# A change to a kernel

A Trainium2 kernel in Tile. Each change is traced through the code before it is run; then its result is given, and at the end why.

## The inputs

From the reference program:

~~~python
D_MODEL = 1024
BATCH = 1
SEQ = 2048
DEPTH = 1
CHUNK = 64
MIX_WIDTH = D_MODEL
RET_WIDTH = MIX_WIDTH // 2
RWKV_WIDTH = MIX_WIDTH - RET_WIDTH
RET_HEADS = 4
RET_HEAD_DIM = RET_WIDTH // RET_HEADS
RWKV_HEAD_DIM = 64
RWKV_HEADS = RWKV_WIDTH // RWKV_HEAD_DIM
DECAY_LORA = 64
AAA_LORA = 64
GATE_LORA = 128
RWKV_COLS = 3 * RWKV_WIDTH + DECAY_LORA + AAA_LORA + GATE_LORA
IN_COLS = 4 * RET_WIDTH + RWKV_COLS
N_GROUPS = 4
EXPERTS_PER_GROUP = 8
N_EXPERTS = N_GROUPS * EXPERTS_PER_GROUP
TOP_K = 2
D_EXPERT = 512
MOE_BLOCK = 128
ROPE_BASE = 10000.0
NORM_EPS = 1e-6
RET_GN_EPS = 1e-5
RWKV_GN_EPS = 64e-5
kernel_name = 'hymba_retnet_rwkv7_hiermoe_block'
_drawn_inputs = setup_inputs
def setup_inputs(seed: int = 0) -> dict:
    key = jax.random.key(seed)
    ks = jax.random.split(key, 24)
    L, D = DEPTH, D_MODEL
    nrm = lambda k, shape, s: jax.random.normal(k, shape, jnp.float32) * s
    return {
        'x': nrm(ks[0], (BATCH, SEQ, D), 1.0),
        'norm1_gain': 1.0 + nrm(ks[1], (L, D), 0.02),
        'w_in': nrm(ks[2], (L, D, IN_COLS), D ** -0.5),
        'ret_gn_gain': 1.0 + nrm(ks[3], (L, RET_WIDTH), 0.02),
        'rwkv_mu': jax.random.uniform(ks[4], (L, RWKV_COLS), jnp.float32),
        'rwkv_w0': nrm(ks[5], (L, RWKV_WIDTH), 0.5) + 0.5,
        'rwkv_w_up': nrm(ks[6], (L, DECAY_LORA, RWKV_WIDTH), 0.5 * DECAY_LORA ** -0.5),
        'rwkv_a0': nrm(ks[7], (L, RWKV_WIDTH), 0.5),
        'rwkv_a_up': nrm(ks[8], (L, AAA_LORA, RWKV_WIDTH), 0.5 * AAA_LORA ** -0.5),
        'rwkv_g_up': nrm(ks[9], (L, GATE_LORA, RWKV_WIDTH), GATE_LORA ** -0.5),
        'rwkv_k_k': 0.85 + nrm(ks[10], (L, RWKV_WIDTH), 0.05),
        'rwkv_k_a': 1.0 + nrm(ks[11], (L, RWKV_WIDTH), 0.05),
        'rwkv_r_k': nrm(ks[12], (L, RWKV_HEADS, RWKV_HEAD_DIM), 0.1),
        'rwkv_gn_gain': 1.0 + nrm(ks[13], (L, RWKV_WIDTH), 0.02),
        'w_out': nrm(ks[14], (L, MIX_WIDTH, D), MIX_WIDTH ** -0.5),
        'norm2_gain': 1.0 + nrm(ks[15], (L, D), 0.02),
        'w_route_group': nrm(ks[16], (L, D, N_GROUPS), D ** -0.5),
        'b_route_group': nrm(ks[17], (L, N_GROUPS), 0.01),
        'w_route_expert': nrm(ks[18], (L, D, N_EXPERTS), D ** -0.5),
        'b_route_expert': nrm(ks[19], (L, N_EXPERTS), 0.01),
        'w_gate': nrm(ks[20], (L, N_EXPERTS, D, D_EXPERT), D ** -0.5),
        'w_up': nrm(ks[21], (L, N_EXPERTS, D, D_EXPERT), D ** -0.5),
        'w_down': nrm(ks[22], (L, N_EXPERTS, D_EXPERT, D), D_EXPERT ** -0.5),
        'final_norm_gain': 1.0 + nrm(ks[23], (D,), 0.02),
    }
def setup_inputs(seed=0):
    import zlib
    import numpy as np
    out = dict(_drawn_inputs(seed))
    spreads = {}
    factors = {'ret_gn_gain': 13.111,
     'rwkv_k_k': 24.046,
     'rwkv_gn_gain': 14.589,
     'b_route_group': 24.42,
     'b_route_expert': 14.198,
     'final_norm_gain': 8.472,
     'norm2_gain': 4.261}
    for name, (base, spread) in spreads.items():
        noise = np.random.default_rng([zlib.crc32(name.encode()), seed]).standard_normal(out[name].shape)
        drawn = base * np.exp(spread * noise) if base else spread * noise
        out[name] = __import__('jax').numpy.asarray(drawn.astype(out[name].dtype))
    for name, factor in factors.items():
        out[name] = (out[name] * factor).astype(out[name].dtype)
    return out
~~~

## The kernel

This version passes the check below. Parts that the changes do not touch are left out, as marked.

~~~python
import math
from contextlib import ExitStack
import numpy as np
import concourse.bass as bass
import concourse.tile as tile
from concourse import mybir
F32 = mybir.dt.float32
F32R = mybir.dt.float32r
BF16 = mybir.dt.bfloat16
I32 = mybir.dt.int32
AF = mybir.ActivationFunctionType
ALU = mybir.AluOpType
AX = mybir.AxisListType
PSUM = bass.MemoryType.PSUM
DRAM = bass.MemoryType.DRAM
S = 2048
TS = 2176
D = 1024
G = 512
NG = S // G
SG = 256
C0 = math.exp(-0.5)
PRI, PRW, PRF, PRC, PRO = 9000, 6000, 6000, 7000, 0
PB = (2,) * 7 + (1, 1)
HL2 = 2
HLD = {2: 4}
FB = (3, 3, 3, 3, 2, 1, 1)
NRAW, NSP = 7, ((2, 1, 1), (2, 1, 1), (2, 1, 1))
SPLITS = ("av ap av vp", "av ap av av", "av ap av vp")
PRP, PRQ, PRN, PRA, PRM, PRT = 3000, 9000, 8, 6, 0, 0
RSC = 128.0 ** -0.5
PC = {"mu": (0, 14), "w0": (14, 4), "a0": (18, 4), "k_k": (22, 4), "k_a": (26, 4), "r_k": (30, 4),
      "gn": (34, 4), "rgn": (38, 4)}
CC = {}
def _const_blob():
    p = np.arange(128)
    parts = []
    def add(name, a):
        a = np.asarray(a, np.float32).reshape(128, -1)
        off = sum(x.shape[1] for x in parts)
        CC[name] = (off, a.shape[1])
        parts.append(a)
    same = (p[:, None] // 64 == p[None, :] // 64).astype(np.float32)
# ... lines 44 to 46 left out
    s, t = p[:, None] % 64, p[None, :] % 64
    add("maskp", np.where(p[None, :] < 64, s < t, s <= t))
    g = 1.0 - np.exp2(-5.0 - np.arange(4, dtype=np.float64))
    lg = np.log(g)
# ... lines 51 to 63 left out
def _xident():
    xi = np.zeros((4, 32, 8, 32), np.float32)
    for q in range(4):
        for r in range(8):
            xi[q, :, r, 4 * r + q] = 1.0
    return xi.reshape(128, 8, 32)
# ... lines 70 to 72 left out
    def add(name, a):
        a = np.asarray(a, np.float32)
        off[name] = (sum(x.shape[1] for x in parts), a.shape[1])
        parts.append(a)
# ... lines 77 to 80 left out
    row = lambda a: np.broadcast_to(np.asarray(a, np.float32)[None], (128, len(a)))
# ... lines 82 to 86 left out
def _rope_tables():
    half = 64
    inv = np.float32(10000.0) ** (-(np.arange(half, dtype=np.float32)) / np.float32(half))
    inv = (10000.0 ** (-np.arange(half, dtype=np.float64) / half)).astype(np.float32)
    ang = (np.arange(S, dtype=np.float32)[None, :] * inv[:, None]).astype(np.float32)
    c, s = np.cos(ang.astype(np.float64)), np.sin(ang.astype(np.float64))
    return (np.concatenate([c, c], 0).astype(np.float32), np.concatenate([s, -s], 0).astype(np.float32))
def build(tc, A, out, dbg=None, phases=3):
    nc = tc.nc
    V, SC, GP, PE, SY = nc.vector, nc.scalar, nc.gpsimd, nc.tensor, nc.sync
    es = ExitStack()
    dram = es.enter_context(tc.tile_pool(name="dram", bufs=1, space=DRAM))
    pf_d = dram.tile([14, 128, S], F32, name="pf_d")
    mx_d = dram.tile([8, 128, S], F32, name="mx_d")
    h_d = dram.tile([S, D], F32, name="h_d")
    xt_d = dram.tile([S, D], F32, name="xt_d")
    yb_d = dram.tile([2 * S, D], F32, name="yb_d")
    tab_d = dram.tile([32 * TS, 1], F32, name="tab_d")
    nl_d = dram.tile([16, 32, 32, 32], F32, name="nl_d")
    xl_d = dram.tile([16, 32, 32, 32], F32, name="xl_d")
    def mk(lab):
        if dbg is not None:
            dbg.setdefault("marks", []).append((lab, int(nc.get_next_instruction_name()[2:])))
    def mm(o, l, r, start=True, stop=True):
        PE.matmul(o, l, r, start=start, stop=stop)
    def rsqrt(pool, v, n, tag):
        y = pool.tile([128, n], F32, name=f"rs_y{n}", tag=f"rsy{n}")
        t = pool.tile([128, n], F32, name=f"rs_t{n}", tag=f"rst{n}")
        hx = pool.tile([128, n], F32, name=f"rs_h{n}", tag=f"rsh{n}")
        V.tensor_scalar(y.bitcast(I32), v.bitcast(I32), 1, None, op0=ALU.arith_shift_right)
        V.tensor_scalar(y.bitcast(I32), y.bitcast(I32), -1.0, float(0x5F3759DF), op0=ALU.mult, op1=ALU.add)
        V.tensor_scalar(hx, v, -0.5, None, op0=ALU.mult)
        for _ in range(3):
            V.tensor_tensor(t, y, y, op=ALU.mult)
            V.tensor_tensor(t, t, hx, op=ALU.mult)
            V.scalar_tensor_tensor(y, t, 1.5, y, op0=ALU.add, op1=ALU.mult)
        return y
    def split_w(hl, raw):
        SC.copy(hl[:, 0], raw)
        V.tensor_tensor(hl[:, 1], raw, hl[:, 0].bitcast(F32), op=ALU.subtract)
    def split_ps(ps, dst_h, dst_l):
        SC.copy(dst_h, ps)
        V.tensor_tensor(dst_l, ps, dst_h.bitcast(F32), op=ALU.subtract)
    rw, ga = ExitStack(), ExitStack()
    def opener(stack, side):
        return lambda n, b, **kw: stack.enter_context(tc.tile_pool(name=n, bufs=b, side=side, reuse_waits="tile", **kw))
    lp, gp = opener(rw, "left"), opener(ga, "right")
    tr, rp, sm, cp = lp("tr", 8), lp("rp", 1), lp("sm", 2), lp("cp", 1)
    pb, pr, py, pz = lp("pb", 2, space=PSUM), lp("pr", 1, space=PSUM), lp("py", 1, space=PSUM), lp("pz", 1, space=PSUM)
    gc, xp, ntp = gp("gc", 1), gp("xp", 4), gp("ntp", 1)
    wh, wr, ev, rk, rc = gp("wh", 3), gp("wr", 4), gp("ev", 3), gp("rk", 2), gp("rc", 4)
    pj, pkb = gp("pj", 2, space=PSUM), gp("pk", 1, space=PSUM)
    if True:
        cst = cp.tile([128, CST.shape[1]], F32, name="cst")
        SY.dma_start(cst, A["cst"])
        csg = gc.tile([128, CSG.shape[1]], F32, name="csg")
        SY.dma_start(csg, A["csg"])
        def cc(n, t=cst):
            o, w = CC[n]
            return t[:, o:o + w]
        ident, blk2, sel2, maskp = cc("ident"), cc("blk2"), cc("sel2"), cc("maskp")
        scanm, dmask, qdec, kdec = cc("scanm"), cc("dmask", csg), cc("qdec", csg), cc("kdec", csg)
        pcol = cp.tile([128, 42], F32, name="pcol")
        SY.dma_start(pcol, A["pcol"])
        def pcl(n, i):
            o, _ = PC[n]
            return pcol[:, o + i:o + i + 1]
        def pcr(n):
            o, w = PC[n]
            return pcol[:, o:o + w]
        pd = cp.tile([128, 14 + 4 * 4], F32, name="pd")
# ... lines 158 to 163 left out
        hrg = cp.tile([128, 4], F32, name="hrg")
        V.tensor_scalar(hrg, pcr("rgn"), 0.5, None, op0=ALU.mult)
        hrk = cp.tile([128, 4], F32, name="hrk")
        V.tensor_scalar(hrk, pcr("r_k"), 0.5, None, op0=ALU.mult)
        lw = cp.tile([128, 2, 512], F32, name="lw")
# ... lines 169 to 171 left out
        g1c = cp.tile([128, 8], F32, name="g1c")
        SY.dma_start(g1c, A["g1c"])
        prevc = cp.tile([128, 14], F32, name="prevc")
        V.memset(prevc, 0.0)
        epsn = cp.tile([128, 1], F32, name="epsn")
        V.memset(epsn, 1e-6)
        sbd = cp.tile([128, 4, 128], F32, name="sbd")
        V.memset(sbd, 0.0)
        srt = gc.tile([128, 4, 128], F32, name="srt")
        V.memset(srt, 0.0)
        inv_ = [cp.tile([128, 4, 2, 128], F32, name=f"inv{i}") for i in range(2)]
        for b_ in inv_:
            GP.memset(b_, 0.0)
        mbd = cp.tile([128, 4, 128], F32, name="mbd")
        GP.memset(mbd, 0.0)
        wbd = cp.tile([128, 4, 128], F32, name="wbd")
        GP.memset(wbd, 0.0)
        def soon():
            return tc.high_priority(offset=PRI)
        def wchunk(src):
            raw = wr.tile([128, 512], F32, name="wraw")
            SY.dma_start(raw, src)
            hl = wh.tile([128, 2, 512], F32R, name="whl")
            with soon():
                SC.copy(hl[:, 0], raw)
                V.tensor_tensor(hl[:, 1], raw, hl[:, 0].bitcast(F32), op=ALU.subtract)
            return hl
        def gemm_fm(i, nT):
            ps = pj.tile([128, 512], F32, name="pj")
            for kh in range(2):
                hl = wchunk(A["win"][i, :, kh * 512:(kh + 1) * 512])
                for k in range(4):
                    wa, wb = (hl[:, z, k * 128:(k + 1) * 128] for z in range(2))
                    n = nT[kh * 4 + k]
                    mm(ps, wa, n[:, 0], kh + k == 0, False)
                    mm(ps, wa, n[:, 1], False, False)
                    mm(ps, wb, n[:, 0], False, kh == 1 and k == 3)
            return ps
        def gemm_v(i, nT):
            ps = [pj.tile([128, 2, 256], F32, name="pj") for _ in range(2)]
            for kh in range(4):
                hl = wchunk(A["wv"][i, kh // 2, :, (kh % 2) * 512:(kh % 2 + 1) * 512])
                for q in range(2):
                    for z in range(2):
                        sl = slice((q * 2 + z) * 128, (q * 2 + z + 1) * 128)
                        for k in range(2):
                            wa, wb = (hl[:, y, k * 256:(k + 1) * 256] for y in range(2))
                            n = nT[kh * 2 + k]
                            mm(ps[q][:, z], n[:, 0, sl], wa, z + k + kh == 0, False)
                            mm(ps[q][:, z], n[:, 1, sl], wa, False, False)
                            mm(ps[q][:, z], n[:, 0, sl], wb, False, z == 1 and k == 1 and kh == 3)
            return ps
        XN = {}
        def norm_a(g):
            xs = []
            ss = sm.tile([128, 4], F32, name="ss1")
            for tt in range(4):
                r0 = g * G + tt * 128
                xt = xp.tile([128, D], F32, name="xt")
                SY.dma_start(xt, A["x"][r0:r0 + 128, :])
                sq = ev.tile([128, 512], F32, name="ev").bitcast(BF16)
# ... lines 233 to 239 left out
        def norm_b(g):
            xs, nT = XN.pop(g), []
            for k in range(8):
                ps = pj.tile([128, 512], F32, name="pj")
                for tt in range(4):
                    PE.transpose(ps[:, tt * 128:(tt + 1) * 128], xs[tt][:, k * 128:(k + 1) * 128], ident)
                n = ntp.tile([128, 2, 512], F32R, name=f"nT{k}")
# ... lines 247 to 252 left out
        def rwkv_proj(g, nT):
            for ti in (12, 13, 4, 5, 6, 7, 0, 1, 2, 3, 8, 9, 10, 11):
                ps = gemm_fm(12 + ti, nT)
                fo = ev.tile([128, 512], F32, name="ev")
# ... lines 257 to 264 left out
                elif ti == 13:
                    SC.activation(fo, fo, AF.Tanh, scale=0.5)
                    GP.tensor_scalar(fo, fo, 0.5, 0.5, op0=ALU.mult, op1=ALU.add)
                SY.dma_start(pf_d[ti, :, g * G:(g + 1) * G], fo)
        def head_center(y, nh, hd, eps, sq):
            y3 = y.rearrange("p (h d) -> p h d", h=nh)
            s1 = sm.tile([128, nh], F32, name=f"hs{nh}", tag=f"hs{nh}")
            V.tensor_reduce(s1, y3, axis=AX.X, op=ALU.add)
            V.tensor_scalar(s1, s1, -1.0 / hd, None, op0=ALU.mult)
            GP.tensor_tensor(y3, y3, s1[:, :, None].to_broadcast([128, nh, hd]), op=ALU.add)
            SC.activation(sq, y, AF.Square)
            v1 = sm.tile([128, nh], F32, name=f"hv{nh}", tag=f"hv{nh}")
            V.tensor_reduce(v1, sq.rearrange("p (h d) -> p h d", h=nh), axis=AX.X, op=ALU.add)
            V.tensor_scalar(v1, v1, 1.0 / hd, eps, op0=ALU.mult, op1=ALU.add)
            rs = rsqrt(sm, v1, nh, "hn")
            GP.tensor_tensor(y3, y3, rs[:, :, None].to_broadcast([128, nh, hd]), op=ALU.mult)
        ST, FN = {}, {}
        def rwkv_prep(u):
            t0 = u * 128
            mk(f'prep{u}')
            ar = rp.tile([128, 4, 2, 128], F32, name="ar", bufs=2)
            pt = rp.tile([128, 4, 2, 2, 128], F32, name="pt", bufs=2)
            bkt = rp.tile([128, 2, 512], F32, name="bkt", bufs=2)
            uv = rp.tile([128, 2, 512], F32, name="uv", bufs=2)
            bon = rp.tile([128, 4, 128], F32, name="bon", bufs=3)
            wc = rp.tile([128, 4, 2], F32, name="wc", bufs=2)
            def tmp(tag="tr", **kw):
                return tr.tile([128, 512], F32, name=tag, tag=tag, **kw)
            f3 = lambda x: x.rearrange("p (f t) -> p f t", f=4)
            c8 = lambda x: x.rearrange("p (c t) -> p c t", t=64)
            lo = tr.tile([128, 128], F32, name="lo", bufs=1)
            lg = tr.tile([128, 128], F32, name="lg", bufs=3)
            kt, rt, vt = tmp(), tmp(), tmp()
            SY.dma_start(lo, pf_d[12, :, t0:t0 + 128])
            SY.dma_start(lg, pf_d[13, :, t0:t0 + 128])
            for dst, b in ((kt, 4), (rt, 0), (vt, 8)):
                SY.dma_start(f3(dst), pf_d[b:b + 4, :, t0:t0 + 128].rearrange("f p t -> p f t"))
            psw = pb.tile([128, 4, 128], F32, name="pb")
            for i in range(4):
                mm(psw[:, i], lw[0:64, 0, i * 128:(i + 1) * 128], lo[0:64], i == 0, i == 3)
            psa = pb.tile([128, 4, 128], F32, name="pb")
# ... lines 306 to 308 left out
            for i in range(4):
                SC.activation(f3(sg_)[:, i], psw[:, i], AF.Tanh, bias=hw0[:, i:i + 1], scale=0.5)
                SC.activation(f3(ta)[:, i], psa[:, i], AF.Tanh, bias=ha0[:, i:i + 1], scale=0.5)
                SC.activation(f3(kkr)[:, i], f3(kt)[:, i], AF.Copy, scale=pcl("k_k", i))
                SC.activation(f3(kk2)[:, i], f3(kt)[:, i], AF.Square, scale=pcl("k_k", i))
            GP.tensor_scalar(sg_, sg_, 0.5, 0.5, op0=ALU.mult, op1=ALU.add)
            iw, wt = tmp(), sg_
            for i in range(4):
                V.tensor_tensor_scan(f3(iw)[:, i], scanm, f3(sg_)[:, i], 0.0, op0=ALU.mult, op1=ALU.add)
            SC.activation(wt, iw, AF.Exp, scale=-C0)
            SC.activation(iw, iw, AF.Exp, scale=C0)
            pss = pb.tile([128, 8], F32, name="pb")
            for i in range(4):
                mm(pss, f3(kk2)[:, i], sel2[:, i * 8:(i + 1) * 8], i == 0, i == 3)
            inv8 = sm.tile([128, 8], F32, name="inv8")
            V.tensor_scalar(inv8, pss, 2e-24, None, op0=ALU.max)
            V.reciprocal(inv8, inv8)
            SC.copy(kk2.rearrange("p (h x) -> p h x", x=64), inv8[:, :, None].to_broadcast([128, 8, 64]))
            psi = pb.tile([128, 4, 128], F32, name="pb")
            for i in range(4):
                PE.transpose(psi[:, i], f3(kk2)[:, i], ident)
            inv = kk2
            arv = ar.rearrange("p f c x -> p (f c) x")
            V.scalar_tensor_tensor(arv[:, :, 1:64], c8(kkr)[:, :, 1:64], -1.0, c8(wt)[:, :, 0:63], op0=ALU.mult, op1=ALU.mult)
            V.tensor_scalar(arv[:, :, 0:1], c8(kkr)[:, :, 0:1], -1.0, None, op0=ALU.mult)
            V.tensor_tensor(arv[:, :, 64:128], c8(rt), c8(wt), op=ALU.mult)
            V.tensor_copy(wc.rearrange("p f c -> p (f c)")[:, :, None], c8(wt)[:, :, 63:64])
            bk = tr.tile([128, 8, 128], F32, name="bk", bufs=1)
            V.tensor_tensor(inv, psi.rearrange("p f t -> p (f t)"), kkr, op=ALU.mult)
            V.scalar_tensor_tensor(inv, ta, 1.0, inv, op0=ALU.add, op1=ALU.mult)
            V.tensor_tensor(bk[:, :, 0:64], c8(inv), c8(iw), op=ALU.mult)
            for i in range(4):
                SC.activation(f3(ta)[:, i], f3(ta)[:, i], AF.Identity, bias=oka[:, i:i + 1], scale=hka[:, i:i + 1])
            GP.tensor_tensor(kt, kt, ta, op=ALU.mult)
            V.tensor_tensor(bk[:, :, 64:128], c8(kt), c8(iw), op=ALU.mult)
            for i in range(4):
                V.scalar_tensor_tensor(f3(rt)[:, i], f3(rt)[:, i], hrk[:, i:i + 1], f3(kt)[:, i], op0=ALU.mult, op1=ALU.mult)
            psb = pb.tile([128, 4, 128], F32, name="pb")
            mm(psb.rearrange("p f t -> p (f t)"), blk2, rt)
            V.tensor_tensor(bon, psb, f3(vt), op=ALU.mult)
            psv = pb.tile([128, 512], F32, name="pb")
            for i in range(4):
                PE.transpose(psv[:, i * 128:(i + 1) * 128], f3(vt)[:, i], ident)
            SC.copy(uv[64:128, 0], psv[0:64])
            SC.copy(uv[64:128, 1], psv[64:128])
            for i in range(0, 4, 2):
                for h in range(2):
                    hs = slice(h * 64, h * 64 + 64)
                    psp = pb.tile([128, 4, 128], F32, name="pb")
                    for q in range(4):
                        mm(psp[:, q], bk[hs, i * 2 + q], ar[hs, i + q // 2, q % 2], q == 0, q == 3)
                    V.tensor_tensor(pt[:, i:i + 2, :, h], psp.rearrange("p (f c) x -> p f c x", f=2),
                                    maskp[:, None, None, :].to_broadcast([128, 2, 2, 128]), op=ALU.mult)
                pst = pb.tile([128, 2, 2, 128], F32, name="pb")
                for q in range(4):
                    PE.transpose(pst[:, q % 2, q // 2], bk[:, i * 2 + q], ident)
                SC.copy(bkt[:, :, i * 128:(i + 2) * 128], pst.rearrange("p c f x -> p c (f x)"))
            mk(f'solve{u}')
            for b in range(2):
                SY.dma_start(nl_d[u, b * 16:(b + 1) * 16].rearrange("l s t -> s l t"),
                             pt[b * 32:(b + 1) * 32, :, :, :, b * 32:(b + 1) * 32].rearrange("s f c h t -> s (f c h) t"))
            ln = rp.tile([128, 32, 32], F32, name="ln")
            xl = rp.tile([128, 8, 32], F32, name="xl")
            tm = rp.tile([128, 80], F32, name="tm")
            for q in range(4):
                SY.dma_start(ln[q * 32:(q + 1) * 32], nl_d[u])
            SY.dma_start(xl, A["xident"])
            for t in range(31):
                n, r = 31 - t, t // 4 + 1
                tv = tm[:, 0:r * n].rearrange("p (s n) -> p s n", n=n)
                GP.tensor_tensor(tv, xl[:, 0:r, t:t + 1].to_broadcast([128, r, n]),
                                ln[:, t:t + 1, t + 1:32].to_broadcast([128, r, n]), op=ALU.mult)
                GP.tensor_tensor(xl[:, 0:r, t + 1:32], xl[:, 0:r, t + 1:32], tv, op=ALU.add)
            for q in range(4):
                SY.dma_start(xl_d[u].rearrange("l (r q) t -> q l r t", q=4)[q], xl[q * 32:(q + 1) * 32])
            ST[u] = (ar, pt, bkt, uv, bon, wc, lg)
        def rwkv_inv(u):
            mk(f'inv{u}')
            pt, tt = ST[u][1], inv_[u % 2]
            for i in range(4):
                GP.tensor_copy(mbd[i * 32:(i + 1) * 32, :, i * 32:(i + 1) * 32], pt[0:32, :, i // 2, i % 2, 32:64])
            t1s = rp.tile([128, 4, 32], F32, name="t1s")
            t2s = rp.tile([128, 4, 32], F32, name="t2s")
            for f in range(4):
# ... lines 393 to 399 left out
            ps = py.tile([128, 3, 4, 32], F32, name="psi")
            PE.transpose(ps[:, 0].rearrange("p f x -> p (f x)"), t1s.rearrange("p f x -> p (f x)"), ident)
            V.tensor_copy(t1s, ps[:, 0])
            for f in range(4):
                mm(ps[:, 1, f], mbd[:, f], t1s[:, f], f == 0, f == 3)
            for i in range(4):
                sl = slice(i * 32, (i + 1) * 32)
                (V.tensor_copy if i % 2 else SC.copy)(wbd[sl, :, sl], ps[sl, 1])
            for f in range(4):
                mm(ps[:, 2, f], wbd[:, f], t2s[:, f], f == 0, f == 3)
            for i in range(4):
                c, o = i // 2, (i % 2) * 64
                (V.tensor_copy if i % 2 else SC.copy)(tt[o:o + 32, :, c, o + 32:o + 64], ps[i * 32:(i + 1) * 32, 2])
        def rwkv_chain(u):
            ar, pt, bkt, uv, bon, wc, lg = ST.pop(u)
            tt = inv_[u % 2]
            mk(f'chain{u}')
            for c in range(2):
                psr = pr.tile([128, 8, 64], F32, name="psr")
                for h in range(8):
                    mm(psr[:, h], pt[64:128, h // 2, c, h % 2], uv[64:128, c, h * 64:(h + 1) * 64], h == 0, False)
                for f in range(4):
                    mm(psr[:, 2 * f:2 * f + 2], ar[:, f, c], sbd[:, f], False, f == 3)
                rs_ = rp.tile([128, 4, 64], F32, name="rs_")
                pr4 = psr.rearrange("p (f h) v -> p f h v", h=2)
                V.tensor_copy(rs_[0:64], pr4[0:64, :, 0])
                SC.copy(rs_[64:128], pr4[0:64, :, 1])
                if c == 0:
                    yt = tr.tile([128, 512], F32, name="yt", bufs=2)
                SC.copy(yt[c * 64:c * 64 + 64], psr[64:128].rearrange("p h v -> p (h v)"))
                psu = pz.tile([128, 4, 64], F32, name="psz")
                for f in range(4):
                    mm(psu[:, f], tt[:, f, c], rs_[:, f], f == 0, f == 3)
                u4 = uv[0:64, c].rearrange("p (f h v) -> p f h v", h=2, v=64)
                V.tensor_copy(u4[:, :, 0], psu[0:64])
                SC.copy(u4[:, :, 1], psu[64:128])
                pss_ = pz.tile([128, 4, 128], F32, name="psz")
                for f in range(4):
                    mm(pss_[:, f], bkt[:, c, f * 128:(f + 1) * 128], uv[:, c, f * 128:(f + 1) * 128], f == 0, f == 3)
                for q in range(2):
                    ps_, cs = slice(q * 64, q * 64 + 64), slice(q * 64, q * 64 + 64)
                    V.tensor_tensor(sbd[ps_, :, cs], sbd[ps_, :, cs], pss_[ps_, :, cs], op=ALU.add)
                    V.tensor_tensor(sbd[ps_, :, cs], sbd[ps_, :, cs], wc[ps_, :, c:c + 1].to_broadcast([64, 4, 64]), op=ALU.mult)
                psy = pz.tile([128, 8, 64], F32, name="psz")[0:64]
                for h in range(8):
                    mm(psy[:, h], pt[0:64, h // 2, c, h % 2, 64:128], uv[0:64, c, h * 64:(h + 1) * 64], h == 0, h == 7)
                dst = yt[c * 64:c * 64 + 64]
                V.tensor_tensor(dst, dst, psy.rearrange("p h v -> p (h v)"), op=ALU.add)
            FN[u] = (yt, bon, lg)
        def rwkv_fin(u):
            t0 = u * 128
            yt, bon, lg = FN.pop(u)
            f3 = lambda x: x.rearrange("p (f t) -> p f t", f=4)
            mk(f'fin{u}')
            head_center(yt, 8, 64, 64e-5, py.tile([128, 512], F32, name="psi"))
            psn = py.tile([128, 4, 128], F32, name="psi")
            for f in range(4):
                PE.transpose(psn[:, f], yt[:, f * 128:(f + 1) * 128], ident)
            mo = f3(yt)
            for f in range(4):
                V.scalar_tensor_tensor(mo[:, f], psn[:, f], pcl("gn", f), bon[:, f], op0=ALU.mult, op1=ALU.add)
            psg = py.tile([128, 4, 128], F32, name="psi")
            for f in range(4):
                mm(psg[:, f], lw[:, 1, f * 128:(f + 1) * 128], lg, f == 0, f == 3)
            V.tensor_tensor(mo, mo, psg, op=ALU.mult)
            SY.dma_start(mx_d[4:8, :, t0:t0 + 128].rearrange("f p t -> p f t"), mo)
        VT = {}
        def ret_head(g, h, nT, cs_t, sn_t):
            def rope(ps, nm):
                t1 = rk.tile([128, 512], F32, name=nm)
                t_2 = ev.tile([128, 512], F32, name="ev")
                with soon():
                    V.tensor_tensor(t1, ps, cs_t, op=ALU.mult)
                    V.tensor_tensor(t_2[0:64], ps[64:128], sn_t[64:128], op=ALU.mult)
                    V.tensor_tensor(t_2[64:128], ps[0:64], sn_t[0:64], op=ALU.mult)
                GP.tensor_tensor(t1, t1, t_2, op=ALU.add)
                return t1
            kT = rope(gemm_fm(4 + h, nT), "kT")
            qT = rope(gemm_fm(h, nT), "qT")
            gs = rk.tile([128, 512], F32, name="gs")
# ... lines 480 to 483 left out
            if h % 2 == 0:
                vtm = gc.tile([128, 4, 256], F32, name="vtm")
                ps = gemm_v(h // 2, nT)
                with soon():
                    for q in range(2):
                        SC.copy(vtm[:, 2 * q:2 * q + 2], ps[q])
                VT[0] = vtm
            mk(f'core{g}')
# ... lines 492 to 494 left out
        def core(g, h, kT, qT, gs, vtm):
            pk = pj if (g, h) == (NG - 1, 3) else pkb
            pkn = "pj" if pk is pj else "pk"
            vs = slice((h % 2) * 128, (h % 2 + 1) * 128)
            pst = pk.tile([128, 4, 128], F32, name=pkn)
            for b in range(4):
                PE.transpose(pst[:, b], kT[:, b * 128:(b + 1) * 128], ident)
            ktm = rc.tile([128, 4, 128], F32, name="rc")
            SC.activation(ktm, pst, AF.Copy, scale=kdec[:, h:h + 1])
            pss = pk.tile([128, 4, 128], F32, name=pkn)
            for b in range(4):
                bs = slice(b * 128, (b + 1) * 128)
                mm(pss[:, b], kT[:, bs], qT[:, bs], b == 0, b == 3)
            sT = rc.tile([128, 4, 128], F32, name="rc")
            V.tensor_tensor(sT, pss, dmask[:, None, h * 128:(h + 1) * 128].to_broadcast([128, 4, 128]), op=ALU.mult)
            psk = pk.tile([128, 4, 128], F32, name=pkn)
            for b in range(4):
                mm(psk[:, b], ktm[:, b], vtm[:, b, vs], b == 0, b == 3)
            sb = rc.tile([128, 4, 128], F32, name="rc")
            V.tensor_copy(sb[:, 0], srt[:, h])
            for b in range(4):
                dst = sb[:, b + 1] if b < 3 else srt[:, h]
                V.scalar_tensor_tensor(dst, sb[:, b], G128[h], psk[:, b], op0=ALU.mult, op1=ALU.add)
            psy = pk.tile([128, 512], F32, name=pkn)
            for b in range(4):
                bs = slice(b * 128, (b + 1) * 128)
                mm(psy[:, bs], qT[:, bs], sb[:, b], b == 0, b == 3)
            y = rc.tile([128, 512], F32, name="rc")
            SC.activation(y, psy, AF.Copy, scale=qdec[:, h:h + 1])
            psy = pk.tile([128, 512], F32, name=pkn)
            for b in range(4):
                mm(psy[:, b * 128:(b + 1) * 128], sT[:, b], vtm[:, b, vs], b == 0, b == 3)
            V.tensor_tensor(y, y, psy, op=ALU.add)
            head_center(y, 4, 128, 1e-5, pk.tile([128, 512], F32, name=pkn))
            psn = pk.tile([128, 512], F32, name=pkn)
            for b in range(4):
                PE.transpose(psn[:, b * 128:(b + 1) * 128], y[:, b * 128:(b + 1) * 128], ident)
            mo = rc.tile([128, 512], F32, name="rc")
# ... lines 533 to 535 left out
        for g in range(NG):
# ... lines 537 to 561 left out
            cs_t = gc.tile([128, 512], F32, name="cs_t")
            sn_t = gc.tile([128, 512], F32, name="sn_t")
# ... lines 564 to 574 left out
    if True:
        ct = k2.tile([128, CST2.shape[1]], F32, name="ct")
# ... lines 577 to 580 left out
        g2b = k2.tile([128, D], F32, name="g2b")
        SY.dma_start(g2b, A["g2"].broadcast_to([128, D]))
        wrt = k2.tile([128, 8, 36], F32, name="wrt")
        SY.dma_start(wrt, A["wr"])
        brt = k2.tile([128, 36], F32, name="brt")
        SY.dma_start(brt, A["br"].broadcast_to([128, 36]))
        wgt = k2.tile([128, 16, 2], F32, name="wgt")
        base = k2.tile([128, 32], F32, name="base")
        V.tensor_copy(base, eoff)
        g2c = k2.tile([128, 8], F32, name="g2c")
        SY.dma_start(g2c, A["g2c"])
        V.tensor_tensor(wrt, wrt, g2c[:, :, None].to_broadcast([128, 8, 36]), op=ALU.mult)
        fill = hxp.tile([128, TS // 16], F32, name="w4")
        GP.memset(fill, 8192.0)
        for i in range(4):
            SY.dma_start(tab_d.rearrange("(i p t) o -> i p (t o)", i=4, p=128)[i], fill)
        wo = [(wop7 if k == 7 else wop).tile([128, 2, 1024], F32R, name=f"wo{k}") for k in range(8)]
        for k in range(7, -1, -1):
            for hf in range(2):
                raw = mrp.tile([128, 512], F32, name="mraw")
                hs = slice(hf * 512, (hf + 1) * 512)
                SY.dma_start(raw, A["wout"][k][:, hs])
                split_w(wo[k][:, :, hs], raw)
        def w4(t):
            return rwp.tile([128, D], F32, name="raw") if t >= PRN else hxp.tile([128, D], F32, name="w4")
        def tile2(t):
            r0 = t * 128
            mT = []
            for z in range(1, -1, -1):
                raw = mrp.tile([128, 512], F32, name="mraw").rearrange("p (k t) -> p k t", k=4)
                SY.dma_start(raw, mx_d[z * 4:z * 4 + 4, :, r0:r0 + 128].rearrange("k p t -> p k t"))
                m = mtp.tile([128, 2, 4, 128], F32R, name="mT")
# ... lines 613 to 616 left out
            ps = [accr.tile([128, 512], F32, name="acc") for _ in range(2)]
            for k in range(7, -1, -1):
                ma, mb = (mT[k // 4][:, z, k % 4] for z in range(2))
                for n in range(2):
                    ns = slice(n * 512, (n + 1) * 512)
                    mm(ps[n], ma, wo[k][:, 0, ns], k == 7, False)
                    mm(ps[n], mb, wo[k][:, 0, ns], False, False)
                    mm(ps[n], ma, wo[k][:, 1, ns], False, k == 0)
            for n in range(2):
                ns = slice(n * 512, (n + 1) * 512)
                with soon():
                    V.tensor_tensor(hx[:, ns], ps[n], hx[:, ns], op=ALU.add)
            return hx
        def post(tiles):
            t0, n = tiles[0][0], len(tiles)
            ss = s2.tile([128, 2, 2], F32, name="ss")[:, 0:n]
            psl = tpp.tile([128, n, 36], F32, name="tp")
            for q, (t, hx) in enumerate(tiles):
                xT = []
                for hf in range(2):
                    ps = accl.tile([128, 4, 128], F32, name="acc") if t >= PRA else tpp.tile([128, 4, 128], F32, name="tp")
                    for k in range(4):
                        PE.transpose(ps[:, k], hx[:, (hf * 4 + k) * 128:(hf * 4 + k + 1) * 128], ident)
                    xT.append(xhp.tile([128, 4, 128], F32, name="xh"))
                    SC.copy(xT[hf], ps)
                for hf in range(2):
                    sq = xhp.tile([128, 512], BF16, name="sq", bufs=1)
# ... lines 644 to 647 left out
            def sm_(nm, *shape, dt=F32, **kw):
                return s2.tile([128, 2, *shape], dt, name=nm, **kw)[:, 0:n]
            def over(x, m):
                return x[:, :, None].to_broadcast([128, n, m])
            def row(x, m):
                return x[:, None, :].to_broadcast([128, n, m])
            v = sm_("sv")
            V.tensor_tensor(v, ss[:, :, 0], ss[:, :, 1], op=ALU.add)
# ... lines 656 to 660 left out
            def first(val, m_, iot, nm):
                m = sm_(nm + "m")
                V.tensor_reduce(m, val, axis=AX.X, op=ALU.max)
                eq = sm_(nm + "e", m_)
                V.tensor_tensor(eq, val, over(m, m_), op=ALU.is_equal)
                V.scalar_tensor_tensor(eq, eq, -64.0, row(iot, m_), op0=ALU.mult, op1=ALU.add)
                i = sm_(nm + "i")
                V.tensor_reduce(i, eq, axis=AX.X, op=ALU.min)
                V.tensor_tensor(eq, eq, over(i, m_), op=ALU.is_equal)
                return m, eq
# ... lines 671 to 676 left out
            V.tensor_reduce(gp, ge, axis=AX.X, op=ALU.add)
            gob = goh[:, :, :, None].to_broadcast([128, n, 4, 8])
            ie = sm_("ie", 4, 8, bufs=1)
            V.tensor_tensor(ie, lg[:, :, 4:36].rearrange("p n (g j) -> p n g j", g=4), gob, op=ALU.mult)
# ... lines 681 to 691 left out
            oh = s2.tile([128, 2, 2, 32], F32, name="oh", bufs=1)[:, :, 0:n]
            for j, o in enumerate((oh1, oh2)):
                V.tensor_tensor(oh[:, j].rearrange("p n (g j) -> p n g j", g=4), gob,
                                o[:, :, None, :].to_broadcast([128, n, 4, 8]), op=ALU.mult)
            os_ = sm_("os", 32, bufs=1)
            V.tensor_tensor(os_, oh[:, 0], oh[:, 1], op=ALU.add)
            psc = tpp.tile([128, n + 1, 32], F32, name="tp")
# ... lines 699 to 704 left out
            sl = s2.tile([128, 2, 2], F32, name="sl")[:, :, 0:n]
# ... lines 706 to 708 left out
            si = s2.tile([128, 2, 2], I32, name="si")[:, :, 0:n]
            V.tensor_copy(si, sl)
            for q in range(n):
                for j in range(2):
                    GP.indirect_dma_start(out=tab_d, out_offset=bass.IndirectOffsetOnAxis(ap=si[:, j, q:q + 1], axis=0),
                                          in_=tokv[:, j * 16 + t0 + q:j * 16 + t0 + q + 1], in_offset=None)
            den = sm_("den")
# ... lines 716 to 740 left out
        xbs = [xbp.tile([128, D], F32, name=f"xb{i}") for i in range(2)]
        hd1 = xbp.tile([128, 512], F32, name="hd1")
        for t in (*xbs, hd1):
            GP.memset(t, 0.0)
        zr = xbp.tile([128, 512], BF16, name="zr")
        GP.memset(zr, 0.0)
        RAW = []
        ET = mybir.EngineType
        MS = {ET.PE, ET.Activation, ET.DVE, ET.Pool}
        def raw_load(src):
            raw = rwp.tile([128, D], F32, name="raw")
            SY.dma_start(raw.rearrange("p (k c) -> p k c", k=src.shape[1]) if len(src.shape) == 3 else raw, src)
            RAW.append(raw)
        def chunk(hi, lo):
            raw = RAW.pop(0)
            hl = hlp.tile([128, 2, 1024], F32R, name="hl")
            (SC.copy if hi is SC else hi.tensor_copy)(hl[:, 0], raw)
            lo.tensor_tensor(hl[:, 1], raw, hl[:, 0].bitcast(F32), op=ALU.subtract)
            return hl
        mk("tab")
        tb = k2.tile([32, 192], F32, name="tb")
        SY.dma_start(tb, tab_d.rearrange("(e s) o -> e (s o)", e=32)[:, 0:192])
        vi, ti, pst = [], [], []
        for b in range(2):
            n = 128 - 64 * b
            ps = tpp.tile([n, 32], F32, name="tp")
            PE.transpose(ps, tb[:, b * 128:b * 128 + n], ident[0:32, 0:32])
            vi.append(k2.tile([n, 32], I32, name=f"vi{b}"))
            ti.append(k2.tile([n, 32], I32, name=f"ti{b}"))
            V.tensor_copy(vi[b], ps)
            pst.append(ps)
        def token_of(ti_, v_, n, pool_, nm):
            t = pool_.tile([v_.shape[0], n], F32, name=nm)
            V.tensor_scalar(t, v_, 2047.5, -2048.0, op0=ALU.is_gt, op1=ALU.mult)
            V.tensor_tensor(ti_, t, v_, op=ALU.add)
        for b in range(2):
            token_of(ti[b], pst[b], 32, k2, f"tif{b}")
        cnt = k2.tile([1, 4, 32], F32, name="cnt")
# ... lines 779 to 784 left out
        cni = k2.tile([1, 3, 32], I32, name="cni")
        V.tensor_copy(cni, cnt[:, 1:4])
        anyf = k2.tile([1, 1], F32, name="anyf")
        V.tensor_reduce(anyf, cnt[:, 3], axis=AX.X, op=ALU.add)
        anyi = k2.tile([1, 1], I32, name="anyi")
        V.tensor_copy(anyi, anyf)
        SPL = [[(V if a == "v" else SC, GP if b == "p" else V) for a, b in p.split()] for p in SPLITS]
        XB = {}
        def gather(i):
            e, b = divmod(i, 2)
            xb = xbs[i % 2]
            GP.indirect_dma_start(out=xb[0:128 - 64 * b], out_offset=None, in_=xt_d,
                                  in_offset=bass.IndirectOffsetOnAxis(ap=ti[b][:, e:e + 1], axis=0),
                                  bounds_check=S - 1, oob_is_err=False)
            XB[i] = xb
        XT = {}
        def turn(i, hf):
            if hf == 0:
                XT[i] = xtp.tile([128, 2, 8, 128] if i % 2 == 0 else [128, 8, 128], F32R, name=f"xT{i % 2}")
            xT, xb = XT[i], XB[i]
            ps = tpp.tile([128, 4, 128], F32, name="tp")
            hs = slice(hf * 4, hf * 4 + 4)
            for k in range(4):
                PE.transpose(ps[:, k], xb[:, (hf * 4 + k) * 128:(hf * 4 + k + 1) * 128], ident)
            if i % 2 == 0:
                split_ps(ps, xT[:, 0, hs], xT[:, 1, hs])
            else:
                split_ps(ps[:, :, 0:64], xT[:, hs, 0:64], xT[:, hs, 64:128])
        def stage_src(st):
            e, w = st
            if w < 2:
                src = A["wg" if w == 0 else "wu"][e]
                return [src[c * 256:(c + 1) * 256, :].rearrange("(k p) c -> p k c", p=128) for c in range(4)]
            return [A["wd"][e][c * 128:(c + 1) * 128, :] for c in range(4)]
# ... lines 819 to 822 left out
        SRC = [(si, c, s_) for si, st in enumerate(stages) for c, s_ in enumerate(stage_src(st))]
        CH = {si: [] for si in range(len(stages))}
        NL = [0, 0]
        def loads(n):
            while NL[0] < min(n, len(SRC)):
                raw_load(SRC[NL[0]][2])
                NL[0] += 1
        def splits(n):
            for _ in range(n):
                if NL[1] < len(SRC):
                    si, c, _s = SRC[NL[1]]
                    CH[si].append(chunk(*SPL[stages[si][1]][c]))
                    NL[1] += 1
                    loads(NL[1] + NRAW)
        HF = []
        def h_load(n, eng=SY):
            for t in range(len(HF), min(len(HF) + 2 * n, 16), 2):
                ht = hlp.tile([128, 2, D], F32, name="hl")
                eng.dma_start(ht, h_d[t * 128:(t + 2) * 128, :].rearrange("(t p) c -> p t c", p=128))
                HF.extend([ht[:, 0], ht[:, 1]])
        PS, HT, HD = {}, {}, []
        def pair(ps, lhs, hl, wa_of, nk):
            for k in range(nk):
                wa, wb = wa_of(hl, k)
                if k == 0:
                    mm(ps, lhs[:, k], wa, True, False)
                mm(ps[0:64], lhs[:, k, 0:64], wb, False, False)
                if k:
                    mm(ps, lhs[:, k], wa, False, k == nk - 1)
        def w_in(hl, k):
            return (hl[k // 2][:, z, (k % 2) * 512:(k % 2 + 1) * 512] for z in range(2))
        def w_dn(n):
            return lambda hl, k: (hl[k][:, z, n * 512:(n + 1) * 512] for z in range(2))
# ... lines 856 to 873 left out
        def mms64(st, hl, pss):
            e, w = st
            if w < 2:
                pair(pss[0], XT[2 * e + 1], hl, w_in, 8)
            else:
                for n in range(2):
                    pair(pss[n], HT[2 * e + 1], hl, w_dn(n), 4)
        def rows64(ps, dst):
            t = tmp.tile([64, 512], F32, name="lo64")
            SC.copy(t, ps[64:128])
            V.tensor_tensor(dst, ps[0:64], t, op=ALU.add)
        GT = {}
        def gate(i):
            pg = PS.pop((i, 0))[0]
            if i % 2 == 0:
                hd = hdp.tile([128, 512], F32, name="hd0")
                SC.activation(hd, pg, AF.Silu)
            else:
                hd = hd1
                rows64(pg, hd[0:64])
                SC.activation(hd[0:64], hd[0:64], AF.Silu)
            GT[i] = hd
        def hidden(i):
            hd, pu = GT.pop(i), PS.pop((i, 1))[0]
            if i % 2 == 0:
                V.tensor_tensor(hd, hd, pu, op=ALU.mult)
            else:
                up = tmp.tile([64, 512], F32, name="up")
                rows64(pu, up)
                V.tensor_tensor(hd[0:64], hd[0:64], up, op=ALU.mult)
            HD.append((i, hd))
        def hidden_turn(i, hd):
            ps = tpp.tile([128, 4, 128], F32, name="tp")
            for k in range(4):
                PE.transpose(ps[:, k], hd[:, k * 128:(k + 1) * 128], ident)
            if i % 2 == 0:
                hT = htp.tile([128, 2, 4, 128], F32R, name="hT0")
                split_ps(ps, hT[:, 0], hT[:, 1])
            else:
                hT = htp.tile([128, 4, 128], F32R, name="hT1")
                split_ps(ps[:, :, 0:64], hT[:, :, 0:64], hT[:, :, 64:128])
            HT[i] = hT
        def result(i):
            e, b = divmod(i, 2)
            pn = PS.pop((i, 2))
            if e < 30:
                yo = yop.tile([128 - 64 * b, D], F32, name=f"yo{b}")
            else:
                yo = rwp.tile([128, D], F32, name="raw")[0:128 - 64 * b]
# ... lines 923 to 930 left out
        def evict(st):
            e, w = st
            for b in range(2):
                i = 2 * e + b
                if w == 0:
                    gate(i)
                if w == 1:
                    XT.pop(i)
                    hidden(i)
                if w == 2:
                    result(i)
                    HT.pop(i)
        mk("moe")
        FL = {}
# ... lines 945 to 952 left out
        with tc.manual_schedule(engines=MS):
            for si, st in enumerate(stages):
# ... lines 955 to 961 left out
                for b in range(2):
                    PS[(2 * e + b, w)] = [(accl if b else accr).tile([128, 512], F32, name="acc") for _ in range(nps)]
# ... lines 964 to 987 left out
        gfb = k2.tile([128, D], F32, name="gfb", tag="g2b")
# ... lines 989 to 991 left out
        with tc.If(nov > 0):
            with tc.For_i(0, 32, 1) as e:
                nb = nc.values_load(cni[0:1, 2, bass.ds(e, 1)], min_val=0, max_val=15)
                with tc.For_i(0, nb, 1) as j:
                    tc_ = s2.tile([128, 1], F32, name="tc_")
                    SY.dma_start(tc_, tab_d[bass.ds(e * TS + j * 128 + 192, 128), :])
                    vo = s2.tile([128, 1], I32, name="vo")
                    to = s2.tile([128, 1], I32, name="to")
# ... lines 1000 to 1005 left out
                    xT = xtp.tile([128, 8, 128], F32, name="xT1")
                    for hf in range(2):
                        ps = tpp.tile([128, 4, 128], F32, name="tp")
# ... lines 1009 to 1011 left out
                    pgu = [accr.tile([128, 512], F32, name="acc") for _ in range(2)]
                    for m, wn in enumerate(("wg", "wu")):
                        for k in range(8):
                            w = rwp.tile([128, 512], F32, name="raw")
                            SY.dma_start(w, A[wn][bass.ds(e, 1), k * 128:(k + 1) * 128, :].rearrange("o p c -> (o p) c"))
                            mm(pgu[m], xT[:, k], w, k == 0, k == 7)
                    hd = hdp.tile([128, 512], F32, name="hd0")
                    SC.activation(hd, pgu[0], AF.Silu)
                    V.tensor_tensor(hd, hd, pgu[1], op=ALU.mult)
                    ps = tpp.tile([128, 4, 128], F32, name="tp")
                    for k in range(4):
                        PE.transpose(ps[:, k], hd[:, k * 128:(k + 1) * 128], ident)
                    hT = htp.tile([128, 4, 128], F32, name="hT1")
                    V.tensor_copy(hT, ps)
                    py_ = [accl.tile([128, 512], F32, name="acc") for _ in range(2)]
                    for k in range(4):
                        w = rwp.tile([128, D], F32, name="raw")
# ... lines 1029 to 1031 left out
                    yo = yop.tile([128, D], F32, name="yo0")
# ... lines 1033 to 1038 left out
        for NB in FB:
            ss = s2.tile([128, NB], F32, name=f"ssf{NB}")
            for i in range(NB):
                t = t0 + i
                if t >= len(HF):
                    ht = rwp.tile([128, D], F32, name="raw")
# ... lines 1045 to 1047 left out
                y1 = rwp.tile([128, D], F32, name="raw")
                y2 = rwp.tile([128, D], F32, name="raw")
# ... lines 1050 to 1088 left out
def kernel(**inputs):
# ... lines 1090 to 1094 left out
    for name, a in prepare(inputs).items():
        arrays[f"in_{name}_dram"] = a
        aps[name] = nc.dram_tensor(f"in_{name}_dram", a.shape, mybir.dt.from_np(a.dtype), kind="ExternalInput").ap()
    out = nc.dram_tensor("out_0_dram", (S, D), F32, kind="ExternalOutput").ap()
# ... lines 1099 to 1103 left out
~~~

## The check

Each version is built for the chip and then run in the instruction-level simulator with its race detector on. The run must end, and the outputs must be finite and agree with the reference within bounds. A version can fail by a data race, a semaphore race, a deadlock, NaN or inf, wrong values, a read of memory that it has not written, or a refusal by the build. The simulator fills memory that was never written with NaN and refuses most reads of bytes that still belong to an earlier tile. Tile gives a tile its slot at its first write; tiles of one tag take their slots in the order in which the code first writes them, while other ready work may be reordered; a deadlock over slots is found when the kernel is built. The race detector takes semaphore waits and drains, with what follows from them, as order. Queue order serves between TensorE's matmuls and transposes, except in the row-tile case below; on another engine it does not order a compute instruction's write after an earlier compute instruction's read, whatever the distance. It also counts as data races, when nothing orders them, two engines on one PSUM bank and 32-partition quadrant, reads included; two matmuls from different row tiles of one tiling mode into one bank and quadrant; and two Pool instructions in which different Q7 cores both read or both write the same 16 partitions, the cores being counted from each operand's start partition. A wait on an engine's compute instruction covers its earlier compute instructions. Most reads of SBUF or PSUM bytes last written under another tensor's name are refused, padding included.

## Change 1, to the kernel above

~~~diff
--- before.py
+++ after.py
@@ -336,11 +336,15 @@
             bk = tr.tile([128, 8, 128], F32, name="bk", bufs=1)
             V.tensor_tensor(inv, psi.rearrange("p f t -> p (f t)"), kkr, op=ALU.mult)
             V.scalar_tensor_tensor(inv, ta, 1.0, inv, op0=ALU.add, op1=ALU.mult)
-            V.tensor_tensor(bk[:, :, 0:64], c8(inv), c8(iw), op=ALU.mult)
+            for h in range(2):
+                hs = slice(h * 64, h * 64 + 64)
+                V.tensor_tensor(bk[hs, :, h * 64:h * 64 + 64], c8(inv)[hs], c8(iw)[hs], op=ALU.mult)
             for i in range(4):
                 SC.activation(f3(ta)[:, i], f3(ta)[:, i], AF.Identity, bias=oka[:, i:i + 1], scale=hka[:, i:i + 1])
             GP.tensor_tensor(kt, kt, ta, op=ALU.mult)
-            V.tensor_tensor(bk[:, :, 64:128], c8(kt), c8(iw), op=ALU.mult)
+            for h in range(2):
+                hs = slice(h * 64, h * 64 + 64)
+                V.tensor_tensor(bk[hs, :, 64 - h * 64:128 - h * 64], c8(kt)[hs], c8(iw)[hs], op=ALU.mult)
             for i in range(4):
                 V.scalar_tensor_tensor(f3(rt)[:, i], f3(rt)[:, i], hrk[:, i:i + 1], f3(kt)[:, i], op0=ALU.mult, op1=ALU.mult)
             psb = pb.tile([128, 4, 128], F32, name="pb")
@@ -349,24 +353,33 @@
             psv = pb.tile([128, 512], F32, name="pb")
             for i in range(4):
                 PE.transpose(psv[:, i * 128:(i + 1) * 128], f3(vt)[:, i], ident)
-            SC.copy(uv[64:128, 0], psv[0:64])
-            SC.copy(uv[64:128, 1], psv[64:128])
+            uvh = uv.rearrange("p c (f h v) -> p c f h v", h=2, v=64)
+            GP.memset(uvh[0:64, :, :, 0], 0.0)
+            GP.memset(uvh[64:128, :, :, 1], 0.0)
+            for c in range(2):
+                pv = psv[c * 64:c * 64 + 64].rearrange("p (f h v) -> p f h v", h=2, v=64)
+                SC.copy(uvh[64:128, c, :, 0], pv[:, :, 0])
+                SC.copy(uvh[0:64, c, :, 1], pv[:, :, 1])
             for i in range(0, 4, 2):
                 for h in range(2):
                     hs = slice(h * 64, h * 64 + 64)
                     psp = pb.tile([128, 4, 128], F32, name="pb")
                     for q in range(4):
                         mm(psp[:, q], bk[hs, i * 2 + q], ar[hs, i + q // 2, q % 2], q == 0, q == 3)
-                    V.tensor_tensor(pt[:, i:i + 2, :, h], psp.rearrange("p (f c) x -> p f c x", f=2),
-                                    maskp[:, None, None, :].to_broadcast([128, 2, 2, 128]), op=ALU.mult)
+                    for z in range(2):
+                        zs = slice(z * 64, z * 64 + 64)
+                        V.tensor_tensor(pt[zs, i:i + 2, :, z ^ h], psp[zs].rearrange("p (f c) x -> p f c x", f=2),
+                                        maskp[zs, None, None, :].to_broadcast([64, 2, 2, 128]), op=ALU.mult)
                 pst = pb.tile([128, 2, 2, 128], F32, name="pb")
                 for q in range(4):
                     PE.transpose(pst[:, q % 2, q // 2], bk[:, i * 2 + q], ident)
                 SC.copy(bkt[:, :, i * 128:(i + 2) * 128], pst.rearrange("p c f x -> p c (f x)"))
             mk(f'solve{u}')
             for b in range(2):
-                SY.dma_start(nl_d[u, b * 16:(b + 1) * 16].rearrange("l s t -> s l t"),
-                             pt[b * 32:(b + 1) * 32, :, :, :, b * 32:(b + 1) * 32].rearrange("s f c h t -> s (f c h) t"))
+                for h in range(2):
+                    SY.dma_start(nl_d[u, b * 16 + h:b * 16 + 16:2].rearrange("l s t -> s l t"),
+                                 pt[h * 64 + b * 32:h * 64 + b * 32 + 32, :, :, 0, b * 32:(b + 1) * 32]
+                                 .rearrange("s f c t -> s (f c) t"))
             ln = rp.tile([128, 32, 32], F32, name="ln")
             xl = rp.tile([128, 8, 32], F32, name="xl")
             tm = rp.tile([128, 80], F32, name="tm")
@@ -386,7 +399,7 @@
             mk(f'inv{u}')
             pt, tt = ST[u][1], inv_[u % 2]
             for i in range(4):
-                GP.tensor_copy(mbd[i * 32:(i + 1) * 32, :, i * 32:(i + 1) * 32], pt[0:32, :, i // 2, i % 2, 32:64])
+                GP.tensor_copy(mbd[i * 32:(i + 1) * 32, :, i * 32:(i + 1) * 32], pt[i % 2 * 64:i % 2 * 64 + 32, :, i // 2, 0, 32:64])
             t1s = rp.tile([128, 4, 32], F32, name="t1s")
             t2s = rp.tile([128, 4, 32], F32, name="t2s")
             for f in range(4):
@@ -416,8 +429,8 @@
             mk(f'chain{u}')
             for c in range(2):
                 psr = pr.tile([128, 8, 64], F32, name="psr")
-                for h in range(8):
-                    mm(psr[:, h], pt[64:128, h // 2, c, h % 2], uv[64:128, c, h * 64:(h + 1) * 64], h == 0, False)
+                for f in range(4):
+                    mm(psr[:, 2 * f:2 * f + 2], pt[:, f, c, 1], uv[:, c, f * 128:(f + 1) * 128], f == 0, False)
                 for f in range(4):
                     mm(psr[:, 2 * f:2 * f + 2], ar[:, f, c], sbd[:, f], False, f == 3)
                 rs_ = rp.tile([128, 4, 64], F32, name="rs_")
@@ -430,9 +443,9 @@
                 psu = pz.tile([128, 4, 64], F32, name="psz")
                 for f in range(4):
                     mm(psu[:, f], tt[:, f, c], rs_[:, f], f == 0, f == 3)
-                u4 = uv[0:64, c].rearrange("p (f h v) -> p f h v", h=2, v=64)
-                V.tensor_copy(u4[:, :, 0], psu[0:64])
-                SC.copy(u4[:, :, 1], psu[64:128])
+                u4 = uv[:, c].rearrange("p (f h v) -> p f h v", h=2, v=64)
+                V.tensor_copy(u4[0:64, :, 0], psu[0:64])
+                SC.copy(u4[64:128, :, 1], psu[64:128])
                 pss_ = pz.tile([128, 4, 128], F32, name="psz")
                 for f in range(4):
                     mm(pss_[:, f], bkt[:, c, f * 128:(f + 1) * 128], uv[:, c, f * 128:(f + 1) * 128], f == 0, f == 3)
@@ -440,11 +453,13 @@
                     ps_, cs = slice(q * 64, q * 64 + 64), slice(q * 64, q * 64 + 64)
                     V.tensor_tensor(sbd[ps_, :, cs], sbd[ps_, :, cs], pss_[ps_, :, cs], op=ALU.add)
                     V.tensor_tensor(sbd[ps_, :, cs], sbd[ps_, :, cs], wc[ps_, :, c:c + 1].to_broadcast([64, 4, 64]), op=ALU.mult)
-                psy = pz.tile([128, 8, 64], F32, name="psz")[0:64]
-                for h in range(8):
-                    mm(psy[:, h], pt[0:64, h // 2, c, h % 2, 64:128], uv[0:64, c, h * 64:(h + 1) * 64], h == 0, h == 7)
-                dst = yt[c * 64:c * 64 + 64]
-                V.tensor_tensor(dst, dst, psy.rearrange("p h v -> p (h v)"), op=ALU.add)
+                psy = [q.tile([128, 4, 64], F32, name=n)[0:64] for q, n in ((pz, "psz"), (pr, "psr"))]
+                d4 = yt[c * 64:c * 64 + 64].rearrange("p (f h v) -> p f h v", h=2, v=64)
+                for h in range(2):
+                    hs = slice(h * 64, h * 64 + 64)
+                    for f in range(4):
+                        mm(psy[h][:, f], pt[hs, f, c, 0, 64:128], u4[hs, :, h][:, f], f == 0, f == 3)
+                    V.tensor_tensor(d4[:, :, h], d4[:, :, h], psy[h], op=ALU.add)
             FN[u] = (yt, bon, lg)
         def rwkv_fin(u):
             t0 = u * 128
~~~

### Trace

1. Hunks in order.
- `bk` writes split by `h`: for partitions 64:128 the column halves swap.
- `uv`: two new Pool memsets, four ScalarE copies from `psv`.
- `pt`: written per half `z` into slot `z ^ h`, from `psp` (tag pb).
- `nl_d` stores: four DMAs with a step-2 row slice.
- `mbd` copy: new source partitions of `pt`.
- `psr`: eight K=64 matmuls become four K=128.
- `u4`: new partitions.
- `psy`: two PSUM tiles, tags psz and psr.

2. Layout of `bk`. Call b = `inv*iw`, k = `kt*iw`. h=0: partitions 0:64, columns 0:64 b, columns `64:128` k. h=1: partitions 64:128, columns 64:128 b, columns `64-64:128-64` = 0:64 k. All four quarters are written. Each instruction has both SBUF inputs on the same `hs`, so they start in one quadrant.

3. Layout of `uv`. `psv` partitions are tokens c*64+s, columns f*128+h*64+v. V of head 0 goes to `uvh[64:128, c, :, 0]`, V of head 1 to `uvh[0:64, c, :, 1]`. The memsets zero `[0:64, ..., 0]` and `[64:128, ..., 1]`. The four quarters are disjoint and cover the tile, so no NaN enters the K=128 matmuls. The memset pattern (c, f, v) has three free dims of fp32 in SBUF, legal on Pool.

4. Do the two memsets race on Q7 cores? The check counts cores from each operand's start partition. The first: cores 0-3 on partitions 0:64. The second: cores 0-3 on partitions 64:128. The 16-partition groups are disjoint, so no group is written by two different cores. On the next use of the slot (u+2), the same memset maps the same cores to the same partitions. No other Pool instruction shown writes `uv`.

5. Layout of `pt`. `psp` output partitions are the columns of `bk[hs]`. h=0: z=0 is b rows, slot 0^0=0; z=1 is k rows, slot 1. h=1: z=0 is k rows, slot 1; z=1 is b rows, slot 1^1=0. So slot 0 holds b rows (head 0 on 0:64, head 1 on 64:128); slot 1 holds k rows (head 1 on 0:64, head 0 on 64:128). Over i=0,2 every f, c, slot and half is written. `maskp` uses `s = p % 64`, so both halves carry the same mask. One input is PSUM, one SBUF. Both new readers of the `psp` bank are VectorE reads, so no second engine touches it.

6. `psr` values. `pt[:, f, c, 1]` is [128,128]; `uv[:, c, f*128:(f+1)*128]` is [128,128]. Columns h=0: partitions 0:64 are zero, 64:128 give k-rows of head 0 times V0. Columns h=1: 0:64 give head 1 times V1, 64:128 zero. This equals the old result, provided the zeros still stand. U is written by `u4[0:64, :, 0]` and `u4[64:128, :, 1]` only after `psr` of the same c has read them; c=1 uses other columns. Each u takes a fresh tile with fresh memsets. Flags: f=0 starts and clears the bank's bits on all four quadrants; f=1..3 overwrite 128 columns each; the `ar` matmuls add. 512 fp32 fill one bank.

7. `pss_` values. After the transpose, `bkt` partitions 0:64 hold b for head-0 columns and k for head-1 columns; 64:128 the reverse. `uv` now holds U0 and V1 on 0:64, V0 and U1 on 64:128. Diagonal block h=0: b0·U0 + k0·V0. Block h=1: k1·V1 + b1·U1. Only diagonal blocks are added to `sbd`. Correct.

8. `nl_d`. Old row l = b*16 + f*4 + c*2 + h. New slice `b*16+h : b*16+16 : 2` gives 8 rows: b=0,h=0: 0,2..14; b=1,h=1: 17,19..31. Index j = f*2+c gives l = b*16+h+2j, the same. The source `(f c)` merge: f step 512, c step 256, so it merges. Partitions h*64+b*32 are the b rows of head h in slot 0. All 32 rows are written.

9. `psy` values and slots. `pt[hs, f, c, 0, 64:128]` and `u4[hs, :, h][:, f]` both start at partition h*64; output [64,64] on partitions 0:64. h=0 runs on row tile 0 into psz, h=1 on row tile 64 into psr's bank: separate banks, and by the Trainium skill, PSUM — Partial Sum Buffer, different row tiles cannot access the same bank at the same time. With bufs=1, `psy[1]` waits for the three readers of `psr` (copies to `rs_` and `yt`), all earlier in code and independent of `psy`. The next `psr` waits for the `d4` add. First writes run psr, psy[1], psr in code order: no cycle. Size 1 KiB is under the tag's 2 KiB. The `pools` are open with `reuse_waits="tile"`, and reuse of a slot is waited.

10. The `mbd` copies: do they race on Q7 cores? Writes: `mbd[i*32:(i+1)*32]`, four disjoint partition ranges. Reads before: i=0..3 all from `pt[0:32]`, core 0 on 0:16, core 1 on 16:32 every time. Reads now: i=0,2 from 0:32, i=1,3 from 64:96. Counted from the operand's start, partitions 64:80 go to core 0 and 80:96 to core 1 for both i=1 and i=3. The same core reads the same group. `pt` has no other Pool accessor in the printed lines; its writers are VectorE, waited by Tile. Values: i = c*2+h, source is b rows 0:32 of head h, columns 32:64, slot 0, as before. Closed among these four copies.

11. Legality of the Pool copy with source start 64 and destination start 32 (i=1) or 96 (i=3). Starts are multiples of 32 with 32 partitions, within a quadrant. The Trainium skill, GPSIMD Engine Reference, gives a reach table per core but says it concerns extended addressing; it does not say which start pairs a copy may take. All starts are quadrant-aligned, and each operand's partitions come from dim 0.

12. VectorE neighbours. `V.tensor_tensor(d4[:, :, h], d4[:, :, h], psy[h])`: at c=1 the SBUF input starts at 64 and the PSUM input at 0; only one SBUF input exists, so the two-quadrant hang does not apply. PSUM engine pairs: `psu[0:64]` on VectorE and `psu[64:128]` on ScalarE use different quadrants. The four `psv` copies are all ScalarE. `d4` h=0 and h=1 touch disjoint columns, both after `SC.copy(yt...)`, a tracked dependency.

13. Removed waits: the old `uv[64:128]` copies and old `psr` matmuls carried only tile dependencies, which Tile regenerates for the replacements. The driving loop and parts of `rwkv_inv` are left out; the `t1s`/`t2s` loads are not visible. Correction to step 9: the name meant is the pools `pr` and `pz`. No SBUF or PSUM growth arises.

14. Weighing. Values match in steps 5 to 10, every read byte has a writer, and no slot cycle forms. The riskiest new access is the row-tile-64 matmul into `psy[1]`, sharing psr's single bank; it is closed by `(pr, "psr")` giving it a bank apart from `psy[0]` and by the slot reuse wait. Next come the Pool memsets, closed against each other by their disjoint partition ranges. The version should pass.

Verdict before the run: it passes the check (chance of passing: 80 in 100).

### Result

The version passed the check.

## Why change 1 passed

A near version failed with a data race:

~~~text
PsumBankConflict: PSUM bank conflict (core 0): PE WRITE(psz_1410) and the earlier PE WRITE(psz_1410) both use PSUM bank 4, partitions 0-31, and nothing orders them: the earlier instruction is PE instruction #834 and engine PE is only synchronized with PE instructions through #823. PSUM collision: two Tensor Engine matmuls from different row tiles (stationary operands at SBUF partitions 0 and 64, tiling mode 64x64) write the same PSUM bank quadrant (partitions 0-63 and 0-63) without ordering. The PE array runs different row tiles of one tiling mode concurrently; on trn2 this is NRT error 1004 (PSUM_COLLISION) at 4 or more fp32 columns per matmul and silently wrong sums at 1-2 columns.
[cut]
~~~

From that version to this one:

~~~diff
--- before.py
+++ after.py
@@ -454,10 +454,11 @@
                     V.tensor_tensor(sbd[ps_, :, cs], sbd[ps_, :, cs], pss_[ps_, :, cs], op=ALU.add)
                     V.tensor_tensor(sbd[ps_, :, cs], sbd[ps_, :, cs], wc[ps_, :, c:c + 1].to_broadcast([64, 4, 64]), op=ALU.mult)
-                psy = pz.tile([128, 8, 64], F32, name="psz")[0:64]
-                for h in range(8):
-                    hs = slice(h % 2 * 64, h % 2 * 64 + 64)
-                    mm(psy[:, h], pt[hs, h // 2, c, 0, 64:128], uv[hs, c, h * 64:(h + 1) * 64], h == 0, h == 7)
-                dst = yt[c * 64:c * 64 + 64]
-                V.tensor_tensor(dst, dst, psy.rearrange("p h v -> p (h v)"), op=ALU.add)
+                psy = [q.tile([128, 4, 64], F32, name=n)[0:64] for q, n in ((pz, "psz"), (pr, "psr"))]
+                d4 = yt[c * 64:c * 64 + 64].rearrange("p (f h v) -> p f h v", h=2, v=64)
+                for h in range(2):
+                    hs = slice(h * 64, h * 64 + 64)
+                    for f in range(4):
+                        mm(psy[h][:, f], pt[hs, f, c, 0, 64:128], u4[hs, :, h][:, f], f == 0, f == 3)
+                    V.tensor_tensor(d4[:, :, h], d4[:, :, h], psy[h], op=ALU.add)
             FN[u] = (yt, bon, lg)
         def rwkv_fin(u):
~~~

The change puts head 1's b rows on partitions 64:128, so the `psy` matmuls take stationary operands from partition 0 (h=0) and partition 64 (h=1), each 64x64, both with output on partitions 0:64. These are two row tiles. The rule comes from the check and from the Trainium skill, PSUM — Partial Sum Buffer: different row tiles of one tiling mode must not write one bank and quadrant unordered, and queue order does not separate them.

The line `psy = [q.tile([128, 4, 64], F32, name=n)[0:64] for q, n in ((pz, "psz"), (pr, "psr"))]` gives each head its own bank. The near version kept one `psz` tile and alternated `hs = slice(h % 2 * 64, h % 2 * 64 + 64)`. Its message names psz_1410, bank 4, operands at partitions 0 and 64, mode 64x64, outputs 0-63; the pair is likely the first h=0 and h=1 matmuls. Message and skill page agree on error 1004 at 4 or more columns; these write 64.

The kernel before the change also used one `psz` tile, but every matmul read `pt[0:64, ...]`, one row tile. Borrowing `psr` holds because its three readers come earlier in the code and need nothing from `psy`. The chip: not run.

The trace in hindsight. The forecast was right. Step 9 decided it, by placing the two row tiles in separate banks; step 14 named that access as the riskiest. No step's conclusion is false, but step 5's words "no second engine touches it" are too wide: TensorE writes the `psp` bank through `mm(psp[:, q], ...)`, and the VectorE reads are safe because Tile makes them wait for those writes. Step 9 named `reuse_waits="tile"`, whose meaning is not printed. Step 11 closed on quadrant alignment after finding no rule for Pool copies with unequal starts. Step 13 noted the left-out driving loop and `t1s`/`t2s` loads. The pass settles, for the build and the simulator only, the Pool copy's legality, the two `uvh` memsets, the `mbd` copies and the `psr` slot reuse. The trace named no second fault.

To carry over. When a relayout moves 64-row matmul operands to start at partition 64, list the PSUM tile and output partitions of each such matmul, and check that matmuls of one tiling mode from row tiles 0 and 64 never write one bank and quadrant without a wait or an explicit drain.
